# A change to a kernel

A Trainium2 kernel in raw Bass. Each change is traced through the code before it is run; then its result is given, and at the end why.

## The inputs

From the reference program:

~~~python
D_MODEL = 1024
BATCH = 1
SEQ = 1024
DEPTH = 1
DEC_BATCH = 8
DEC_SEQ = 1
PAST_LEN = 8192
PAGE_SIZE = 128
N_META = 16
MIX_WIDTH = D_MODEL
CONV_CH = MIX_WIDTH // 2
CONV_WIDTH = 3
RET_HEADS = 4
QK_DIM = (MIX_WIDTH // 2) // RET_HEADS
V_DIM = (MIX_WIDTH // 2) // RET_HEADS
RET_WIDTH = RET_HEADS * V_DIM
CHUNK = 128
D_FF = 4 * D_MODEL
ROPE_BASE = 10000.0
EPS = 1e-6
IN_WIDTHS = (CONV_CH, CONV_CH, CONV_CH, RET_HEADS * QK_DIM, RET_HEADS * QK_DIM, RET_WIDTH, RET_WIDTH)
IN_TOTAL = sum(IN_WIDTHS)
SPLITS = tuple(int(s) for s in np.cumsum(IN_WIDTHS)[:-1])
kernel_name = "hymba_conv_retention_decode_step"
_drawn_inputs = setup_inputs
def setup_inputs(seed: int = 0) -> dict:
    key = jax.random.key(seed)
    ks = jax.random.split(key, 16)
    f32 = jnp.float32
    return {
        "x_prompt": jax.random.normal(ks[0], (BATCH, SEQ, D_MODEL), f32),
        "x_sample": jax.random.normal(ks[1], (DEC_BATCH, DEC_SEQ, D_MODEL), f32),
        "cache_conv": jax.random.normal(ks[2], (DEPTH, DEC_BATCH, CONV_WIDTH - 1, CONV_CH), f32),
        "state_ret": 0.5 * jax.random.normal(ks[3], (DEPTH, DEC_BATCH, RET_HEADS, QK_DIM, V_DIM), f32),
        "meta_tokens": jax.random.normal(ks[4], (N_META, D_MODEL), f32),
        "norm_mix": 1.0 + 0.02 * jax.random.normal(ks[5], (DEPTH, D_MODEL), f32),
        "w_in": jax.random.normal(ks[6], (DEPTH, D_MODEL, IN_TOTAL), f32) * D_MODEL ** -0.5,
        "conv_w": jax.random.normal(ks[7], (DEPTH, CONV_WIDTH, CONV_CH), f32) * CONV_WIDTH ** -0.5,
        "w_out": jax.random.normal(ks[8], (DEPTH, MIX_WIDTH, D_MODEL), f32) * MIX_WIDTH ** -0.5,
        "norm_mlp": 1.0 + 0.02 * jax.random.normal(ks[9], (DEPTH, D_MODEL), f32),
        "w_up": jax.random.normal(ks[10], (DEPTH, D_MODEL, D_FF), f32) * D_MODEL ** -0.5,
        "w_down": jax.random.normal(ks[11], (DEPTH, D_FF, D_MODEL), f32) * D_FF ** -0.5,
        "norm_final": 1.0 + 0.02 * jax.random.normal(ks[12], (D_MODEL,), f32),
    }
def setup_inputs(seed=0):
    import zlib
    import numpy as np
    out = dict(_drawn_inputs(seed))
    spreads = {}
    factors = {'norm_mlp': 3.573, 'norm_final': 2.859}
    for name, (base, spread) in spreads.items():
        noise = np.random.default_rng([zlib.crc32(name.encode()), seed]).standard_normal(out[name].shape)
        drawn = base * np.exp(spread * noise) if base else spread * noise
        out[name] = __import__('jax').numpy.asarray(drawn.astype(out[name].dtype))
    for name, factor in factors.items():
        out[name] = (out[name] * factor).astype(out[name].dtype)
    return out
~~~

## The kernel

This version passes the check below. Parts that the changes do not touch are left out, as marked.

~~~python
from contextlib import ExitStack
import concourse.bass as bass
import numpy as np
from concourse import mybir
from concourse.alu_op_type import AluOpType as ALU
F32 = mybir.dt.float32
F32R = mybir.dt.float32r
ACT = mybir.ActivationFunctionType
P = 128
D = 1024
META = 16
SEQ = 1024
SAMPLES = 8
# ... lines 14 to 18 left out
KT = D // P
PROMPT = META + SEQ
COLS = PROMPT + SAMPLES
XT = -(-COLS // P)
LAST = COLS - (XT - 1) * P
CHUNKS = XT - 1
SQ = 32
NT = 3
TW = (COLS - META) // NT
START = [META + TW * t for t in range(NT)]
INUNITS = 6
CH = D // 2
# ... lines 31 to 42 left out
TQ = HALF // 2
# ... lines 44 to 48 left out
BANK = (0, 1, 0, 1, 2, 1, 2)
# ... lines 50 to 101 left out
def program(nc, io):
    ctx = ExitStack()
    with ctx:
        place = [16512]
        def at(name, shape, dt, offset):
            return nc.alloc_sbuf_tensor_at(name, [P, *shape], dt, offset=offset)
        def region(size):
            here = place[0]
            place[0] = here + -(-size // 32) * 32
            assert place[0] <= 229344, place[0]
            return here
        def sem(name):
            return ctx.enter_context(nc.semaphore(name))
        W4 = 4 * COLS
# ... lines 116 to 127 left out
        q_rot = at("q_rot", [COLS], F32, o + XT * CH * 4 + W4)
# ... lines 129 to 135 left out
        w = region(4 * 4096)
        w_raw = at("w_raw", [4, 1024], F32, w)
        w2 = region(4 * 4096)
        w_both = at("w_both", [2, 2, 1024], F32R, w2)
        w_hi, w_lo = w_both[:, :, 0, :], w_both[:, :, 1, :]
        rstd_at = region(W4)
        rstd_b = at("rstd_b", [COLS], F32, rstd_at)
        t = region(3 * W4 + XT * P * 4 + 2 * 4096)
        x_raw = at("x_raw", [3, D], F32, t)
        cu = at("cu", [COLS], F32, t)
        u_n = at("u_n", [COLS], F32, t + W4)
        o_tok = at("o_tok", [CHUNKS, P], F32, t + 2 * W4)
        q_dec = at("q_dec", [COLS], F32, t + 2 * W4 + XT * P * 4)
        state = at("state", [SAMPLES, P], F32, t + 3 * W4 + XT * P * 4)
        v_bc = at("v_bc", [SAMPLES, P], F32, t + 3 * W4 + XT * P * 4 + 4096)
        r1, r2 = region(8 * (START[0] + TW)), region(8 * (START[0] + TW))
        rot1 = at("rot1", [2, START[0] + TW], F32, r1)
        rot2 = at("rot2", [2, START[0] + TW], F32, r2)
        prm_raw = at("prm_raw", [P], F32, r2)
        c_rows = at("c_rows", [CH], F32, r1)
        x_blk = [at(f"x_blk{i}", [KT, 4, SQ], F32, t + 3 * W4 + XT * P * 4 + 4096 * i) for i in range(2)]
        k_tok = at("k_tok", [CHUNKS, P], F32, w + 3 * 4096)
        kA_sq = at("kA_sq", [SQ + CH], F32, t + 2 * W4)
        kB_sq = at("kB_sq", [CH], F32, t + 2 * W4 + 4 * (SQ + CH))
        S = at("S", [P], F32, region(512))
        mask = at("mask", [HEADS, P], F32, region(2048))
        dec = at("dec", [HEADS, P], F32, region(2048))
        hsc = at("hsc", [HEADS, 8], F32, region(128))
        ident_at = region(512)
# ... lines 165 to 175 stand in the diff
        s_msk = at("s_msk", [2, P], F32, spare)
        v_tail = at("v_tail", [P], F32, spare + 1024)
        k_meta = at("k_meta", [P], F32, spare + 1536)
        smp = region(128)
        o_smp, sq_smp, std_smp, r_smp = (at(n, [SAMPLES], F32, smp + 32 * i) for i, n in enumerate(("o_smp", "sq_smp", "std_smp", "r_smp")))
# ... lines 181 to 226 left out
        ssq_p, eps_p = small[:, 98:99], small[:, 99:100]
# ... lines 228 to 235 left out
        h_dram = nc.dram_tensor("h_dram", (P, KT, COLS - META), F32, kind="Internal").ap()
        s_dram = nc.dram_tensor("s_dram", (COLS - META,), F32, kind="Internal").ap()
        rx_dram = nc.dram_tensor("rx_dram", (COLS,), F32, kind="Internal").ap()
        r_dram = nc.dram_tensor("r_dram", (COLS - META,), F32, kind="Internal").ap()
        kA_dram = nc.dram_tensor("kA_dram", (P, SQ + CH), F32, kind="Internal").ap()
        kB_dram = nc.dram_tensor("kB_dram", (P, CH), F32, kind="Internal").ap()
        o_dram = nc.dram_tensor("o_dram", (P, CHUNKS * P), F32, kind="Internal").ap()
        m_dram = nc.dram_tensor("m_dram", (UNITS, P, 7, HALF), F32, kind="Internal").ap()
        pair = [ctx.enter_context(nc.psum_tensor(f"pair{i}", [P, 2, 512], F32)) for i in range(4)]
# ... lines 245 to 250 stand in the diff
        ident_in, norm_in, prm_in, tab_in = sem("ident_in"), sem("norm_in"), sem("prm_in"), sem("tab_in")
        vs_out, state_in = sem("vs_out"), sem("state_in")
        sq_moved, kB_moved = sem("sq_moved"), sem("kB_moved")
        state_out, S_out, conv_out = sem("state_out"), sem("S_out"), sem("conv_out")
        y_stored = [sem(f"y_stored{i}") for i in range(4)]
# ... lines 256 to 262 left out
        rot_added, q_ready, u_ready, gate_ready = sem("rot_added"), sem("q_ready"), sem("u_ready"), sem("gate_ready")
        conv_done = sem("conv_done")
        score_done, masked, ktok_ready = sem("score_done"), sem("masked"), sem("ktok_ready")
        turned = sem("turned")
        o_done, o_read, Sinc_done, S_ready = sem("o_done"), sem("o_read"), sem("Sinc_done"), sem("S_ready")
        std_ready, o_normed, yT_done, y_ready = sem("std_ready"), sem("o_normed"), sem("yT_done"), sem("y_ready")
        ksmp_ready, state_dec, state_new = sem("ksmp_ready"), sem("state_dec"), sem("state_new")
        smp_done, smp_read = sem("smp_done"), sem("smp_read")
        silu_done, vtail_ready = sem("silu_done"), sem("vtail_ready")
# ... lines 272 to 667 left out
        def _(act):
# ... lines 669 to 676 left out
            def x_high(i, halves=(0, 1)):
# ... lines 678 to 682 left out
                for hf in halves:
                    act.wait_ge(xT_done, 2 * min(i, BLK[0]) + hf + 1)
                    src = XT_B[i % 2][hf][:, :].rearrange("p (k c) -> p k c", c=P)[:, :, 0:rows_of(i)]
                    if i == XT - 1:
                        s.activation(x_end[:, 4 * hf:4 * hf + 4, 0:LAST], src, ACT.Copy)
                        s.activation(x_end[:, 4 * hf:4 * hf + 4, LAST:32], src[:, :, 0:32 - LAST], ACT.Copy)
                        for c0, c1, r0 in ENDS:
                            ins = s.activation(x_hi[:, 4 * hf:4 * hf + 4, c0:c1], src[:, :, r0:r0 + c1 - c0], ACT.Copy)
                    else:
                        ins = s.activation(x_hi[:, 4 * hf:4 * hf + 4, c0:c1], src, ACT.Copy)
                    ins.then_inc(xhi_done, 1)
            for i in range(XT):
# ... lines 695 to 697 left out
                if i == 0:
                    x_high(0, (0,))
                    act.wait_ge(prm_t, 1)
                    s.activation(prm[:, 0:KT], SMP_B[:, 0:KT], ACT.Copy).then_inc(prm_ready, 1)
                    act.wait_ge(prm_ready, 1)
                    for k in range(KT):
# ... lines 704 to 706 left out
                        s.activation(wv_hi[:, k, :], unit(k // 2, 2)[:, k % 2, :], ACT.Copy, scale=prm[:, GMIX + k:GMIX + k + 1]).then_inc(w_high, 1)
                    act.wait_ge(prm_t, 2)
                    s.activation(prm[:, KT:PROWS], SMP_B[:, KT:PROWS], ACT.Copy).then_inc(prm_ready, 1)
# ... lines 710 to 720 left out
            s.activation(r_rows[0:XT, :], SMP_B[0:XT, 0:P], ACT.Copy).then_inc(prm_ready, 1)
            act.wait_ge(prm_ready, 3)
            act.dma_start(rx_dram[META:PROMPT].rearrange("(c p) -> c p", p=P), r_rows[0:CHUNKS, :]).then_inc(rx_moved, 16)
            for c0, c1, r0 in ENDS:
                act.dma_start(rx_dram[c0:c1].unsqueeze(0), r_rows[CHUNKS:XT, r0:r0 + c1 - c0]).then_inc(rx_moved, 16)
# ... lines 726 to 728 left out
            act.dma_start(rstd_b[:, :], rx_dram[0:COLS].unsqueeze(0).to_broadcast([P, COLS])).then_inc(rx_moved, 16)
            act.wait_ge(main_read, G_IN)
            act.dma_start(io["v_smp"], v[META:LAST, XT - 1, :]).then_inc(vs_out, 16)
            def retention(h, step):
                if step > 0:
                    c = step - 1
                    act.wait_ge(o_done, CHUNKS * h + c + 1)
                    s.activation(o_tok[:, c, :], O_B[:, 0:P], ACT.Copy)
                    s.activation(O_B[:, P:2 * P], O_B[:, 0:P], ACT.Square, accum_out=ms_o[:, c:c + 1]).then_inc(o_read, 1)
                    act.wait_ge(o_read, CHUNKS * h + c + 1)
                if step in (-1, 2):
                    c0, src = (0, kA_sq[:, SQ:SQ + CH]) if step < 0 else (4, kB_sq[:, :])
                    if step < 0:
                        wait_alone(act, sq_moved, MOVED0 + 176 * h + 96)
                        s.activation(k_meta[0:META, :], k_meta[0:META, :], ACT.Copy,
# ... lines 744 to 746 left out
                    s.activation(k_tok[:, c0:c0 + 4, :].rearrange("p c (b s) -> p b c s", s=SQ), src.rearrange("p (b c s) -> p b c s", b=4, s=SQ), ACT.Copy,
                                 scale=hsc[:, bass.ds(h, 1), KDEC:KDEC + 1].rearrange("p a b -> p (a b)")).then_inc(ktok_ready, 1)
            def y_high(parts, l):
                c0, c1 = cols(l)
                for k0, k1 in parts:
                    ins = s.activation(y_hi[:, k0:k1, l, :], y_raw[:, k0:k1, c0:c1], ACT.Copy)
                ins.then_inc(yhi_done, 1)
            def head(h, last):
                for n in range(INUNITS):
                    if n + 1 < INUNITS or not last:
# ... lines 757 to 760 left out
                    for t in range(NT):
# ... lines 762 to 764 left out
                        if j == 4:
                            act.wait_ge(rot_added, 6 * h + 3)
                            s.activation(k_smp, k_rot[:, PROMPT:COLS], ACT.Copy, scale=SCALE).then_inc(ksmp_ready, 1)
                            s.activation(v_tail[0:META, :].unsqueeze(1), v[0:META, XT - 1:XT, bass.ds(h * P, P)], ACT.Copy).then_inc(vtail_ready, 1)
                        if j == 5:
                            wait_alone(act, state_in, 32 * h + 32)
                            s.activation(state[:, :, :], state[:, :, :], ACT.Copy,
                                         scale=hsc[:, bass.ds(h, 1), GAM:GAM + 1].rearrange("p a b -> p (a b)")).then_inc(state_dec, 1)
# ... lines 773 to 789 stand in the diff
                            wait_alone(act, main_read, G_HEAD * h + (G_IN + j + 1))
                            yg = y_raw[:, bass.ds(4 + h, 1), a0:a1]
                            s.activation(yg, yg, ACT.Silu).then_inc(silu_done, 1)
                if last:
                    most, rest = ((0, HEADS - 1), (HEADS, KT)), ((HEADS - 1, HEADS),)
# ... lines 795 to 805 left out
            s.activation(c_rows[0:2 + SAMPLES, :], SMP_B[0:2 + SAMPLES, :], ACT.Copy).then_inc(crows_ready, 1)
            act.wait_ge(crows_ready, 1)
            act.dma_start(io["new_conv_prompt"][0, 0, :, :], c_rows[0:2, :]).then_inc(conv_out, 16)
            act.dma_start(io["new_conv_sample"][0, :, 1, :], c_rows[2:2 + SAMPLES, :]).then_inc(conv_out, 16)
# ... lines 810 to 817 left out
            def first_block(k):
                if k:
                    act.wait_ge(t1_done, k)
                s.activation(b_one[:, :], hid_half(k, 0), ACT.Copy, scale=gain_at(k)).then_inc(one_done, 1)
            def op_split(i, k):
# ... lines 823 to 830 left out
                if i in (1, 4):
                    s.activation(b_hi[i][:, k, :], src, ACT.Copy).then_inc(op_high[i], 1)
                else:
                    s.activation(b_hi[i][:, k, :], src, ACT.Copy, scale=gain_at(n)).then_inc(op_high[i], 1)
            def block_split(i):
# ... lines 836 to 838 left out
                s.activation(b_hi[i][:, :, :], hid[:, n0:n0 + 4, META:META + HALF], ACT.Copy).then_inc(op_high[i], 1)
            def std_rows(t):
# ... lines 841 to 843 left out
                s.activation(std_row[t][0:1, :, :], pair[3][0:1, :, 0:TQ], ACT.Sqrt, scale=1.0 / D, bias=eps[0:1, :]).then_inc(std2_done, 1)
# ... lines 845 to 849 left out
            def up_split(u, i):
# ... lines 851 to 858 left out
                s.activation(up_hi[i][:, :, :], up_source(u, i), ACT.Copy).then_inc(up_high, 1)
# ... lines 860 to 949 left out
            for q, (b, n, ts) in enumerate(DN):
                for i in range(7):
                    if b < BLOCKS - 1 and 7 * n + i in MID_HIGH[b > 0]:
                        mid_split(7 * (b + 1) + MID_HIGH[b > 0][7 * n + i])
                    if b == 0 and i == 0:
                        act.wait_ge(dn_done, 7 * q + 1)
                        s.activation(a1[:, n, :].rearrange("p (t c) -> p t c", c=TQ), pair[BANK[0]][:, :, 0:TQ], ACT.Copy).then_inc(a1_copied, 1)
# ... lines 957 to 986 left out
        def _(dve):
            d = nc.vector
            def low(slot, dst_slot, high_count, lo=w_lo, hi=w_hi):
                dve.wait_ge(w_high, high_count)
                d.tensor_tensor(lo[:, dst_slot, :], w_raw[:, slot, :], hi[:, dst_slot, :], ALU.subtract).then_inc(w_ready, 1)
            dve.sem_inc(y_ready, 2)
            d.memset(eps, EPS).then_inc(const_set, 1)
            d.memset(ones[:, :], 1.0).then_inc(const_set, 1)
            d.memset(rstd_x[:, XT - 1:XT], 0.0).then_inc(const_set, 1)
            def read_v(i):
# ... lines 997 to 1000 left out
                if i == XT - 1:
                    d.tensor_copy(vt[0:rows, :], MAIN[i % 3][32:32 + rows, :]).then_inc(pack_ready, 1)
                    dve.wait_ge(pack_ready, 3)
                    d.tensor_tensor(vt[0:rows, :], src, vt[0:rows, :], ALU.add).then_inc(pack_ready, 1)
                    dve.wait_ge(pack_ready, 4)
                    src = vt[0:rows, :]
                d.tensor_scalar(v[0:rows, i, :], src, rstd_x[0:rows, i:i + 1], None, ALU.mult).then_inc(main_read, 1)
            def row_rms(i):
                rows = rows_of(i)
# ... lines 1010 to 1015 stand in the diff
                    dve.wait_ge(xhi_done, 2 * i + 2)
                    d.tensor_tensor(x_lo[:, :, c0:c1], hid[:, :, c0:c1], x_hi[:, :, c0:c1], ALU.subtract).then_inc(xlo_done, 2)
                    return
                for hf in halves:
                    dve.wait_ge(xhi_done, 2 * i + hf + 1)
                    src = XT_B[i % 2][hf][:, :].rearrange("p (k c) -> p k c", c=P)[:, :, 0:rows_of(i)]
                    if i == XT - 1:
                        d.tensor_tensor(x_end[:, 4 * hf:4 * hf + 4, 32:32 + LAST], src, x_end[:, 4 * hf:4 * hf + 4, 0:LAST], ALU.subtract).then_inc(pack_ready, 1)
                        for c0, c1, r0 in ENDS:
                            ins = d.tensor_tensor(x_lo[:, 4 * hf:4 * hf + 4, c0:c1], src[:, :, r0:r0 + c1 - c0], x_hi[:, 4 * hf:4 * hf + 4, c0:c1], ALU.subtract)
                    else:
                        ins = d.tensor_tensor(x_lo[:, 4 * hf:4 * hf + 4, c0:c1], src, x_hi[:, 4 * hf:4 * hf + 4, c0:c1], ALU.subtract)
                    ins.then_inc(xlo_done, 1)
# ... lines 1029 to 1032 left out
            for i in range(XT):
                if i > 1:
                    x_low(i)
                if i == 0:
                    x_low(0, (0,))
                    for k in range(KT):
# ... lines 1039 to 1041 left out
                        d.scalar_tensor_tensor(out=wv_lo[:, k, :], in0=unit(k // 2, 2)[:, k % 2, :], scalar=prm[:, GMIX + k:GMIX + k + 1],
                                               in1=wv_hi[:, k, :], op0=ALU.mult, op1=ALU.subtract).then_inc(w_ready, 1)
# ... lines 1044 to 1047 left out
                    row_rms(i - 1)
                if i + 1 in BLK:
                    x_turn(i + 1)
            row_rms(XT - 1)
            read_v(XT - 2)
# ... lines 1053 to 1059 stand in the diff
                    dve.wait_ge(S_out, 16 * h + 16)
                    d.tensor_copy(S[:, :], S_B[:, 0:P]).then_inc(S_ready, 1)
                elif step > 0:
                    dve.wait_ge(Sinc_done, 9 * h + step + 1)
                    dve.wait_ge(S_ready, 9 * h + step)
                    d.scalar_tensor_tensor(out=S[:, :], in0=S[:, :], scalar=hsc[:, bass.ds(h, 1), GAMP:GAMP + 1].rearrange("p a b -> p (a b)"),
                                           in1=S_B[:, 0:P], op0=ALU.mult, op1=ALU.add).then_inc(S_ready, 1)
                if 0 <= step < CHUNKS:
                    dve.wait_ge(score_done, CHUNKS * h + step + 1)
                    d.tensor_tensor(s_msk[:, step % 2, :].unsqueeze(1), SC_B[:, 0:P].unsqueeze(1), mask[:, bass.ds(h, 1), :], ALU.mult).then_inc(masked, 1)
            def y_low(parts, l, count):
                c0, c1 = cols(l)
                dve.wait_ge(yhi_done, count)
                for k0, k1 in parts:
                    d.tensor_tensor(y_lo[:, k0:k1, c0:c1], y_raw[:, k0:k1, c0:c1], y_hi[:, k0:k1, l, :], ALU.subtract).then_inc(ylo_done, 1)
            def head(h, last):
                own = [0]
                def mine(ins):
                    own[0] += 1
                    ins.then_inc(dve_own, 1)
                    dve.wait_ge(dve_own, OWN * h + own[0])
                most, rest = ((0, HEADS - 1), (HEADS, KT)), ((HEADS - 1, HEADS),)
                for n in range(INUNITS):
                    for t in range(NT):
# ... lines 1084 to 1091 left out
                        if j == 13:
                            dve.wait_ge(std_ready, h + 1)
                            mine(d.reciprocal(rstd_o[:, 0:CHUNKS], std_o[:, 0:CHUNKS]))
                            d.tensor_tensor(o_tok[:, :, :], o_tok[:, :, :], rstd_o[:, 0:CHUNKS].unsqueeze(2).to_broadcast([P, CHUNKS, P]), ALU.mult).then_inc(o_normed, 1)
                            if not last:
# ... lines 1097 to 1109 stand in the diff
                                d.tensor_tensor(yr, yb.unsqueeze(1), yr, ALU.mult).then_inc(y_ready, 1)
                        if last and j == 17:
                            y_low(most, 0, 1)
                            y_low(rest, 0, 2)
                        dve.wait_ge(main_done, G_HEAD * h + (G_IN + j + 1))
                        if n < 2:
                            sl = j % 2
                            if j >= 2:
                                dve.wait_ge(rot_added, 6 * h + (j - 1))
                            d.tensor_tensor(rot1[:, sl, 0:w], pb[:, 0:w], cosr[:, a0:a1], ALU.mult)
                            d.tensor_tensor(rot2[0:64, sl, 0:w], pb[64:128, 0:w], sinr[64:128, a0:a1], ALU.mult)
                            d.tensor_tensor(rot2[64:128, sl, 0:w], pb[0:64, 0:w], sinr[0:64, a0:a1], ALU.mult).then_inc(main_read, 1)
# ... lines 1122 to 1125 left out
                            if j == 4:
                                d.transpose(kB_sq[:, :].rearrange("p (j c s) -> p c j s", j=4, s=SQ),
                                            k_rot[:, META + CH:PROMPT].rearrange("p (c j s) -> p c j s", j=4, s=SQ)).then_inc(turned, 1)
                        elif n == 2:
                            d.tensor_tensor(u_n[:, a0:a1], pb[:, 0:w], rstd_b[:, a0:a1], ALU.mult).then_inc(main_read, 1)
                        elif n == 3:
                            dve.wait_ge(u_ready, 3 * h + t + 1)
                            d.tensor_tensor(cu[:, a0:a1], pb[:, 0:w], u_n[:, a0:a1], ALU.mult).then_inc(main_read, 1)
                        elif n == 4:
                            d.tensor_tensor(y_raw[:, bass.ds(4 + h, 1), a0:a1], pb[:, 0:TW].unsqueeze(1), rstd_b[:, a0:a1].unsqueeze(1), ALU.mult).then_inc(main_read, 1)
                        else:
                            if t == 0:
                                dve.wait_ge(gate_ready, h + 1)
                            yb = y_raw[:, bass.ds(h, 1), a0:a1]
                            d.tensor_tensor(yb, pb[:, 0:TW].unsqueeze(1), yb, ALU.mult).then_inc(main_read, 1)
                        if chunk_step(2 * j + 1) is not None:
# ... lines 1142 to 1154 stand in the diff
                            def cache(r):
                                rows_ = prm[:, CACHE:PROWS].rearrange("p (b r c) -> p r c b", b=SAMPLES, r=2)
                                return rows_[:, r, bass.ds(h, 1), :]
                            dve.wait_ge(main_read, G_HEAD * h + (G_IN + j + 1))
                            yp = y_raw[:, bass.ds(h, 1), META:PROMPT]
                            ys = y_raw[:, bass.ds(h, 1), PROMPT:COLS]
                            def cucols(c0, c1):
                                return cu[:, c0:c1].unsqueeze(1)
                            d.tensor_scalar(yp, cucols(META - 2, PROMPT - 2), cw(0), None, ALU.mult)
                            mine(d.tensor_scalar(ys, cache(0), cw(0), None, ALU.mult))
                            d.scalar_tensor_tensor(out=yp, in0=cucols(META - 1, PROMPT - 1), scalar=cw(1), in1=yp, op0=ALU.mult, op1=ALU.add)
                            mine(d.scalar_tensor_tensor(out=ys, in0=cache(1), scalar=cw(1), in1=ys, op0=ALU.mult, op1=ALU.add))
                            d.tensor_copy(c_tail[:, bass.ds(h, 1), :], cucols(PROMPT - 2, COLS)).then_inc(ctail_done, 1)
                            d.scalar_tensor_tensor(out=yp, in0=cucols(META, PROMPT), scalar=cw(2), in1=yp, op0=ALU.mult, op1=ALU.add)
                            d.scalar_tensor_tensor(out=ys, in0=cucols(PROMPT, COLS), scalar=cw(2), in1=ys, op0=ALU.mult, op1=ALU.add).then_inc(conv_done, 1)
                if not last:
                    wait_alone(dve, sq_moved, MOVED0 + 176 * h + 176)
                    yr = y_raw[:, bass.ds(4 + h, 1), META:PROMPT].rearrange("p o (c b s) -> p (o c) b s", b=4, s=SQ)
                    d.tensor_tensor(yr, cu[:, 0:CHUNKS * P].rearrange("p (b c s) -> p c b s", b=4, s=SQ), yr, ALU.mult).then_inc(y_ready, 2)
                if last:
                    y_low(most, 1, 3)
                    y_low(rest, 1, 4)
                assert own[0] == OWN
# ... lines 1178 to 1182 left out
            def out_read(j):
# ... lines 1184 to 1187 left out
                d.tensor_tensor(hc, bank[j % 6][:, 0:TW], hc, ALU.add).then_inc(h_done, 1)
            def square_sum(gi):
# ... lines 1190 to 1193 left out
                d.tensor_tensor(ssq_h[:, l, :], ssq_h[:, l, :], h_sq[:, :], ALU.add).then_inc(ssq_done, 1)
            def combine(j, k):
                h11, h12, h21, h22 = hid_half(k, 0), hid_half(k, 1), hid_half(k + 4, 0), hid_half(k + 4, 1)
                if j == 1:
# ... lines 1198 to 1200 left out
                    d.scalar_tensor_tensor(out=h12, in0=h12, scalar=gain_at(k), in1=b_one[:, :], op0=ALU.mult, op1=ALU.subtract).then_inc(t1_done, 1)
                elif j == 2:
# ... lines 1203 to 1205 left out
                    d.scalar_tensor_tensor(out=h12, in0=h22, scalar=gain_at(k + 4), in1=h12, op0=ALU.mult, op1=ALU.subtract).then_inc(t2_done, 1)
                elif j == 3:
                    dve.wait_ge(t2_done, k + 1)
                    dve.wait_ge(one_done, k + 1)
                    d.scalar_tensor_tensor(out=h11, in0=h11, scalar=gain_at(k), in1=h12, op0=ALU.mult, op1=ALU.subtract).then_inc(t3_done, 1)
                else:
# ... lines 1212 to 1215 left out
                    d.scalar_tensor_tensor(out=h21, in0=h21, scalar=gain_at(k + 4), in1=h12, op0=ALU.mult, op1=ALU.subtract).then_inc(t4_done, 1)
            def op_rest(i, k):
# ... lines 1218 to 1220 left out
                if i in (1, 4):
                    if i == 4:
                        dve.wait_ge(conv_out, 48)
                    d.tensor_tensor(b_lo[i][:, k, :], src, b_hi[i][:, k, :], ALU.subtract).then_inc(op_low[i], 1)
                else:
                    d.scalar_tensor_tensor(out=b_lo[i][:, k, :], in0=src, scalar=gain_at(n), in1=b_hi[i][:, k, :], op0=ALU.mult, op1=ALU.subtract).then_inc(op_low[i], 1)
            def block_rest(i):
                dve.wait_ge(op_high[i], 1)
                n0 = 0 if i == 3 else 4
                d.tensor_tensor(b_lo[i][:, :, :], hid[:, n0:n0 + 4, META:META + HALF], b_hi[i][:, :, :], ALU.subtract).then_inc(op_low[i], 1)
# ... lines 1231 to 1375 left out
            def final_norm(i, part=None):
# ... lines 1377 to 1389 left out
                elif part < 2:
                    f0, f1 = CH * part, CH * part + CH
                    ins = d.scalar_tensor_tensor(out=y_out[i % 4][0:rows, f0:f1], in0=final_bank(i)[0:rows, part, :], scalar=rstd_f[0:rows, j:j + 1],
# ... lines 1393 to 1453 left out
        def _(pe):
            m_ = nc.tensor
            def three(out, pairs, waits=None, middle=None):
                for i, (sh, sl, mh, ml) in enumerate(pairs):
# ... lines 1458 to 1461 left out
                    ins = m_.matmul(out, sl, mh, start=False, stop=i == len(pairs) - 1)
# ... lines 1463 to 1465 left out
            def transposes(i, ks=range(KT)):
# ... lines 1467 to 1471 left out
                for k in ks:
# ... lines 1473 to 1476 left out
                    ins = m_.transpose(XT_B[i % 2][k // 4][:, P * (k % 4):P * (k % 4) + rows], x_raw[0:rows, i % 3, P * k:P * k + P], ident[0:rows, 0:rows])
                    if k % 4 == 3:
                        ins.then_inc(xT_done, 1)
            def v_rows(i):
# ... lines 1481 to 1485 left out
                if i == XT - 1:
# ... lines 1487 to 1489 left out
                    for k in range(KT):
                        ins = m_.matmul(MAIN[i % 3][0:LAST, :], x_end[:, k, 0:LAST], wv_lo[:, k, :], start=False, stop=k == KT - 1, skip_group_check=True)
                    ins.then_inc(main_done, 1)
                    return
                out = MAIN[i % 3][:, :]
                if i == 0:
                    for k in range(KT):
                        if k == 1:
                            transposes(0, range(4, KT))
                        if k == KT - 2:
                            pe.wait_ge(prm_in, 48)
                            m_.transpose(SMP_B[:, 0:PROWS], prm_raw[0:PROWS, :], ident[0:PROWS, 0:PROWS]).then_inc(prm_t, 1)
# ... lines 1502 to 1510 left out
                else:
                    for k in range(KT):
                        m_.matmul(out, x_hi[:, k, c0:c1], wv_hi[:, k, :], start=k == 0, stop=False)
                        m_.matmul(out, x_lo[:, k, c0:c1], wv_hi[:, k, :], start=False, stop=False)
                        if k < KT - 1:
                            m_.matmul(out, x_hi[:, k, c0:c1], wv_lo[:, k, :], start=False, stop=False)
                m_.matmul(out, x_hi[:, KT - 1, c0:c1], wv_lo[:, KT - 1, :], start=False, stop=True).then_inc(main_done, 1)
            def keep_warm(n):
                for _ in range(n):
                    m_.matmul(MAIN[2][:, 0:P], ones[:, :], ones[:, :], start=True, stop=True)
# ... lines 1521 to 1525 left out
            m_.transpose(SMP_B[:, 0:KT], prm_raw[0:KT, :], ident[0:KT, 0:KT]).then_inc(prm_t, 1)
            keep_warm(WARM[1])
            for i in range(XT):
# ... lines 1529 to 1531 left out
                if i == XT - 2:
                    pe.wait_ge(rstdx_done, XT)
                    m_.transpose(SMP_B[0:XT, 0:P], rstd_x, ident[:, :]).then_inc(prm_t, 1)
# ... lines 1535 to 1537 left out
            def retention(h, step):
                if step == 0:
                    pe.wait_ge(ktok_ready, 2 * h + 1)
                    wait_alone(pe, vtail_ready, h + 1)
                    m_.matmul(S_B[:, 0:P], k_meta[0:META, :], v_tail[0:META, :], start=True, stop=True).then_inc(Sinc_done, 1)
                elif step > 0:
# ... lines 1544 to 1550 stand in the diff
                    m_.matmul(O_B[:, 0:P], s_msk[:, c % 2, :], vc, start=True, stop=False)
                    m_.matmul(O_B[:, 0:P], q_dec[:, c0:c0 + P], S[:, :], start=False, stop=True).then_inc(o_done, 1)
                    if c == 4:
                        wait_alone(pe, ktok_ready, 2 * h + 2)
                    m_.matmul(S_B[:, 0:P], k_tok[:, c, :], vc, start=True, stop=True).then_inc(Sinc_done, 1)
                if 0 <= step < CHUNKS:
# ... lines 1557 to 1560 left out
                    m_.matmul(SC_B[:, 0:P], k_rot[:, c0:c0 + P], q_dec[:, c0:c0 + P], start=True, stop=True).then_inc(score_done, 1)
            def head(h, last):
                for n in range(INUNITS):
                    pe.wait_ge(w_ready, INUNITS * h + (U_IN + n + 1))
                    for t in range(NT):
                        j = NT * n + t
                        a0, a1 = unit_cols(n, t)
                        pe.wait_ge(main_read, G_HEAD * h + (G_IN + j - 2))
                        middle = None
# ... lines 1570 to 1587 stand in the diff
                                ins = m_.transpose((SC_B, KT_B)[c // 4][:, P * (c % 4):P * (c % 4) + P], o_tok[:, c, :], ident[:, :])
                                if c % 4 == 3:
                                    ins.then_inc(yT_done, 1)
            with pe.Fori(0, HEADS - 1) as h:
                head(h, False)
            head(HEADS - 1, True)
            pe.wait_ge(ctail_done, HEADS)
            pe.wait_ge(smp_read, 2 * HEADS)
            for h in range(HEADS):
                ins = m_.transpose(SMP_B[0:2 + SAMPLES, P * h:P * h + P], c_tail[:, h, :], ident[:, :])
            ins.then_inc(ctailT_done, 1)
            def out_tile(j):
# ... lines 1600 to 1604 left out
                elif j == 3:
                    pe.wait_ge(o_read, CHUNKS * HEADS)
# ... lines 1607 to 1611 left out
                for idx, k in enumerate(K_ORDER):
# ... lines 1613 to 1616 left out
                    m_.matmul(to, sh, mh, start=idx == 0, stop=False)
                    m_.matmul(to, sh, ml, start=False, stop=False)
                    ins = m_.matmul(to, sl, mh, start=False, stop=idx == KT - 1)
                ins.then_inc(main_done, 1)
            def row_sums(t):
# ... lines 1622 to 1625 left out
                for l in range(2):
                    ins = m_.matmul(pair[3][:, l, 0:TQ], ones[:, :], ssq_h[:, l, TQ * t:TQ * t + TQ], start=True, stop=True)
                ins.then_inc(sum_done, 1)
            for j in range(TILES):
                out_tile(j)
            def product(to, shs, sls, mhs, mls, i):
                last = len(mhs) - 1
                more = not STARTS[i]
                for k in range(len(mhs)):
                    m_.matmul(to, shs[k], mhs[k], start=STARTS[i] and k == 0, stop=False, skip_group_check=more)
                    m_.matmul(to, shs[k], mls[k], start=False, stop=False, skip_group_check=more)
                    ins = m_.matmul(to, sls[k], mhs[k], start=False, stop=k == last, skip_group_check=more)
                return ins
            for q in range(UNITS):
                for i in range(7):
# ... lines 1641 to 1662 left out
                    for t in range(2):
                        ins = product(pair[BANK[i]][:, t, 0:TQ], [up_hi[i][:, k, :] for k in range(4)], [up_lo[i][:, k, :] for k in range(4)],
# ... lines 1665 to 1668 left out
            def final_transposes(i, fs=range(KT), early=False):
# ... lines 1670 to 1684 left out
                for f in fs:
                    src = rest_f[:, f, :] if l is None else acc(f % 4, 2 * (f // 4) + l)[:, c0:c1]
                    ins = m_.transpose(final_bank(i)[0:final_rows(i), f // 4, P * (f % 4):P * (f % 4) + P], src, ident[:, :])
                ins.then_inc(fT_done, 1)
            for q, (b, n, ts) in enumerate(DN):
                wi = q if q < NW else q - 3
                for i in range(7):
# ... lines 1692 to 1708 left out
                    for t in ts:
                        c0, c1 = dn_cols(ts) if len(ts) == 1 else (TQ * t, TQ * t + TQ)
                        ins = product(half_bank(i)[:, 0:c1 - c0] if len(ts) == 1 else pair[BANK[i]][:, t, 0:TQ], [dn_hi[wn][i][:, k, :] for k in range(2)], [dn_lo[wn][i][:, k, :] for k in range(2)],
# ... lines 1712 to 1773 left out
~~~

## The check

Each version is built for the chip and then run in the instruction-level simulator with its race detector on. The run must end, and the outputs must be finite and agree with the reference within bounds. A version can fail by a data race, a semaphore race, a deadlock, NaN or inf, wrong values, a read of memory that it has not written, or a refusal by the build. The simulator fills memory that was never written with NaN and refuses most reads of bytes that still belong to an earlier tile.

## Change 1, to the kernel above

~~~diff
--- before.py
+++ after.py
@@ -165,11 +165,17 @@
         ident = at("ident", [P], F32, ident_at)
         ones = at("ones", [P], F32, region(512))
         prm = at("prm", [PROWS], F32, region(4 * PROWS))
-        small = at("small", [104], F32, region(416))
+        small_at = region(416)
+        small = at("small", [104], F32, small_at)
         eps = small[:, 0:1]
         ssq_x, std_x, rstd_x = small[:, 1:10], small[:, 10:19], small[:, 19:28]
         ms_o, std_o, rstd_o = small[:, 28:38], small[:, 38:48], small[:, 48:58]
         k_smp = small[:, 58:66]
+        fold = small[0:2 * SAMPLES, 88:88 + SAMPLES]
+        q_ext = at("q_ext", [2 * SAMPLES], F32R, small_at + 4 * 72)
+        s_hi = at("s_hi", [SAMPLES, P], F32R, r1)
+        o_ext = at("o_ext", [P], F32, r1 + 4096)
+        s_lo = at("s_lo", [SAMPLES, P], F32R, t + 3 * W4 + XT * P * 4 + 4096)
         ssq_f, std_f, rstd_f = small[:, 96:98], small[:, 100:102], small[:, 102:104]
         c_tail = at("c_tail", [HEADS, 2 + SAMPLES], F32, region(160))
         spare = region(2048)
@@ -245,6 +251,7 @@
         bank = [pair[i // 2][:, i % 2, :] for i in range(8)]
         MAIN = bank[0:3]
         O_B, SC_B, KT_B, S_B, SMP_B = bank[3:8]
+        QS_B = pair[2]
         XT_B = [(bank[3], bank[4]), (bank[5], bank[6])]
         x_in, x_half, wv_first = [sem(f"x_in{i}") for i in range(3)], sem("x_half"), sem("wv_first")
         raw_in = [sem(f"raw_in{i}") for i in range(4)]
@@ -773,17 +780,20 @@
                         if chunk_step(2 * j + 1) is not None:
                             retention(h, chunk_step(2 * j + 1))
                         if j == 11:
-                            act.wait_ge(state_new, h + 1)
+                            act.wait_ge(state_new, 2 * h + 1)
                             act.dma_start(io["new_ret_sample"][0, :, bass.ds(h, 1), :, :].rearrange("b h d e -> d (b h) e"), state[:, :, :]).then_inc(state_out, 16)
-                        if j == 12:
-                            act.wait_ge(smp_done, 2 * h + 1)
+                            act.wait_ge(rot_added, 6 * h + 6)
+                            s.activation(s_hi[:, :, :], state[:, :, :], ACT.Copy).then_inc(state_dec, 1)
+                        if j == 15:
+                            act.wait_ge(smp_done, 3 * h + 2)
                             s.activation(o_smp[:, :], SMP_B[:, 0:SAMPLES], ACT.Copy)
                             s.activation(sq_smp[:, :], SMP_B[:, 0:SAMPLES], ACT.Square).then_inc(smp_read, 1)
+                        if j == 12:
                             s.activation(std_o[:, 0:CHUNKS], ms_o[:, 0:CHUNKS], ACT.Sqrt, scale=1.0 / DK, bias=eps).then_inc(std_ready, 1)
                             act.wait_ge(S_ready, 9 * h + 9)
                             act.dma_start(io["new_ret_prompt"][0, 0, bass.ds(h, 1), :, :].rearrange("h d e -> (h d) e"), S[:, :]).then_inc(S_out, 16)
-                        if j == 13:
-                            act.wait_ge(smp_done, 2 * h + 2)
+                        if j == 16:
+                            act.wait_ge(smp_done, 3 * h + 3)
                             s.activation(std_smp[:, :], SMP_B[:, SAMPLES:2 * SAMPLES], ACT.Sqrt, scale=1.0 / DK, bias=eps).then_inc(smp_read, 1)
                         if n == 4:
                             a0, a1 = narrow(t)
@@ -1010,6 +1020,7 @@
                 dve.wait_ge(stdx_done, i + 1)
                 d.reciprocal(rstd_x[0:rows, i:i + 1], std_x[0:rows, i:i + 1]).then_inc(rstdx_done, 1)
             dve.wait_ge(ident_in, 16)
+            d.tensor_tensor(fold, ident[0:2 * SAMPLES, 0:SAMPLES], ident[0:2 * SAMPLES, SAMPLES:2 * SAMPLES], ALU.add)
             def x_low(i, halves=(0, 1)):
                 c0, c1 = tok(i)
                 if i in BLK:
@@ -1053,7 +1064,7 @@
             low(0, 0, U_IN + 1)
             read_v(XT - 1)
             dve.wait_ge(rope_ready, 1)
-            OWN = 5
+            OWN = 5 + 1 + 7
             def retention(h, step):
                 if step == 0:
                     dve.wait_ge(Sinc_done, 9 * h + 1)
@@ -1097,13 +1108,27 @@
                                 dve.wait_ge(o_normed, h + 1)
                                 d.transpose(u_n[:, 0:CHUNKS * P].rearrange("p (j c s) -> p c j s", j=4, s=SQ),
                                             o_tok[:, :, :].rearrange("p c (j s) -> p c j s", s=SQ)).then_inc(turned, 1)
-                        if j == 15:
+                        if j == 14:
+                            dve.wait_ge(smp_done, 3 * h + 1)
+                            for b in range(SAMPLES):
+                                part = QS_B[0:2 * SAMPLES, b // 4, P * (b % 4):P * (b % 4) + P]
+                                if b == 0:
+                                    mine(d.tensor_scalar(o_ext[0:2 * SAMPLES, :], part, fold[:, b:b + 1], None, ALU.mult))
+                                else:
+                                    ins = d.scalar_tensor_tensor(out=o_ext[0:2 * SAMPLES, :], in0=part, scalar=fold[:, b:b + 1], in1=o_ext[0:2 * SAMPLES, :], op0=ALU.mult, op1=ALU.add)
+                                    if b < SAMPLES - 1:
+                                        mine(ins)
+                            ins.then_inc(masked, 1)
+                        if j == 16:
                             dve.wait_ge(smp_read, 2 * h + 2)
                             mine(d.reciprocal(r_smp[:, :], std_smp[:, :]))
                             mine(d.tensor_tensor(o_smp[:, :], o_smp[:, :], r_smp[:, :], ALU.mult))
                             dve.wait_ge(silu_done, 3 * h + 3)
                             ys = y_raw[:, bass.ds(4 + h, 1), PROMPT:COLS]
                             d.tensor_tensor(ys, o_smp[:, :].unsqueeze(1), ys, ALU.mult)
+                        if j == 15:
+                            if last:
+                                dve.wait_ge(silu_done, 3 * h + 3)
                             for i, yb in enumerate((SC_B, KT_B) if last else ()):
                                 dve.wait_ge(yT_done, i + 1)
                                 yr = y_raw[:, bass.ds(4 + h, 1), META + CH * i:META + CH * i + CH]
@@ -1142,13 +1167,20 @@
                             retention(h, chunk_step(2 * j + 1))
                         if 7 <= j < 11:
                             if j == 7:
-                                dve.wait_ge(state_dec, h + 1)
+                                dve.wait_ge(state_dec, 2 * h + 1)
                                 dve.wait_ge(state_in, 32 * h + 32)
                                 dve.wait_ge(ksmp_ready, h + 1)
                             for b in (2 * j - 14, 2 * j - 13):
                                 last_b = d.scalar_tensor_tensor(out=state[:, b, :], in0=v_bc[:, b, :], scalar=k_smp[:, b:b + 1], in1=state[:, b, :], op0=ALU.mult, op1=ALU.add)
                             if j == 10:
                                 last_b.then_inc(state_new, 1)
+                        if j == 12:
+                            dve.wait_ge(rot_added, 6 * h + 6)
+                            qs = q_rot[:, PROMPT:COLS]
+                            mine(d.tensor_copy(q_ext[:, 0:SAMPLES], qs))
+                            d.tensor_tensor(q_ext[:, SAMPLES:2 * SAMPLES], qs, q_ext[:, 0:SAMPLES], ALU.subtract)
+                            dve.wait_ge(state_dec, 2 * h + 2)
+                            d.tensor_tensor(s_lo[:, :, :], state[:, :, :], s_hi[:, :, :], ALU.subtract).then_inc(state_new, 1)
                         if j == 11:
                             def cw(r):
                                 return prm[:, bass.ds(h + (CW + 4 * r), 1)]
@@ -1544,7 +1576,7 @@
                     c = step - 1
                     c0 = META + P * c
                     vc = v[:, c, bass.ds(h * P, P)]
-                    pe.wait_ge(masked, CHUNKS * h + c + 1)
+                    pe.wait_ge(masked, 9 * h + c + 1)
                     pe.wait_ge(S_ready, 9 * h + c + 1)
                     if c:
                         pe.wait_ge(o_read, CHUNKS * h + c)
@@ -1570,18 +1602,25 @@
                         if chunk_step(2 * j) is not None:
                             def middle():
                                 retention(h, chunk_step(2 * j))
+                        if j == 13:
+                            def middle():
+                                pe.wait_ge(state_new, 2 * h + 2)
+                                for hb in range(2):
+                                    m_.matmul(QS_B[0:2 * SAMPLES, hb, :], q_ext[:, :], s_hi[:, 4 * hb:4 * hb + 4, :].rearrange("p b e -> p (b e)"),
+                                              start=True, stop=False, skip_group_check=True)
+                                    ins = m_.matmul(QS_B[0:SAMPLES, hb, :], q_ext[:, 0:SAMPLES], s_lo[:, 4 * hb:4 * hb + 4, :].rearrange("p b e -> p (b e)"),
+                                                    start=False, stop=True, skip_group_check=True)
+                                ins.then_inc(smp_done, 1)
+                        if j == 15:
+                            def middle():
+                                pe.wait_ge(smp_read, 2 * h + 1)
+                                m_.matmul(SMP_B[:, SAMPLES:2 * SAMPLES], ones[:, :], sq_smp[:, :], start=True, stop=True).then_inc(smp_done, 1)
                         three(MAIN[t][:, 0:a1 - a0], w_pairs(n % 2, x_hi, x_lo, a0, a1), middle=middle).then_inc(main_done, 1)
                         if chunk_step(2 * j + 1) is not None:
                             retention(h, chunk_step(2 * j + 1))
-                        if j == 12:
-                            pe.wait_ge(state_new, h + 1)
-                            pe.wait_ge(rot_added, 6 * h + 6)
-                            for b in range(SAMPLES):
-                                ins = m_.matmul(SMP_B[:, b:b + 1], state[:, b, :], q_rot[:, PROMPT + b:PROMPT + b + 1], start=True, stop=True)
-                            ins.then_inc(smp_done, 1)
-                        if j == 13:
-                            pe.wait_ge(smp_read, 2 * h + 1)
-                            m_.matmul(SMP_B[:, SAMPLES:2 * SAMPLES], ones[:, :], sq_smp[:, :], start=True, stop=True).then_inc(smp_done, 1)
+                        if j == 14:
+                            pe.wait_ge(masked, 9 * h + 9)
+                            m_.matmul(SMP_B[:, 0:SAMPLES], o_ext[0:2 * SAMPLES, :], fold, start=True, stop=True).then_inc(smp_done, 1)
                         if j == 14 and last:
                             pe.wait_ge(o_normed, h + 1)
                             for c in range(CHUNKS):
~~~

### Trace

1. Diff in order.
   - `small` gets a named offset. New: `fold` = floats 88..95 on 16 partitions, `q_ext` = floats 72..87, `s_hi` at `r1`, `o_ext` at `r1 + 4096`, `s_lo` at the bytes of `v_bc`.
   - `QS_B = pair[2]`.
   - ACT: `state_new` wait becomes 2h+1, `s_hi` copy at j=11 with a second `state_dec`, `SMP_B` reads move to j=15 and j=16.
   - DVE: `fold` set once, `OWN` = 13, fold loop at j=14, sample normalisation at j=16, last-head `yr` loop stays at j=15, `state_dec` wait 2h+1, `q_ext`/`s_lo` at j=12.
   - PE: `masked` wait 9h+c+1, QS matmuls in the middle of j=13, square sum in the middle of j=15, fold matmul after j=14.

2. Sizes. COLS = 1048, XT = 9, CHUNKS = 8, TW = 344, W4 = 4192. `r1` and `r2` each hold 8·360 = 2880 bytes, a multiple of 32, so `r2` = r1+2880 and the pair ends at r1+5760. `s_hi` is 8·128·4 = 4096 bytes and spills into `r2`; `o_ext` takes 4096..4608. Both stay inside the pair. `q_ext` ends at float 88, `fold` at 96, where `ssq_f` starts; `k_smp` ends at 66. Lines 181 to 226 are left out, so other names in floats 72..95 cannot be excluded, but no printed one is there.

3. Does `s_hi` overwrite rotation products still being read? ACT writes after `rot_added >= 6h+6`, which is all six adds of the head (k in n=0, q in n=1). DVE writes `rot1` again at j=0 of head h+1, having passed `smp_done >= 3h+1` at j=14, which the PE raises on the last QS matmul. `o_ext` is at r2+1216..1728 and overlaps `rot2` slot 0 (0..1440). Its PE reader raises `smp_done` 3h+2; DVE at j=16 waits `smp_read >= 2h+2`, which follows `smp_done` 3h+3. Both directions are ordered. `c_rows`, late in `r1`, is written by ACT after the same chain.

4. Does `s_lo` clash with `v_bc`? DVE reads `v_bc` at j=7..10 and writes `s_lo` at j=12, on one FIFO engine, with `state_new`, `state_dec` round trips between. The reload of `v_bc` for head h+1 lies in left-out lines. The old PE read of `state` at j=12 also needed a guard before its reload, and both loads count into `state_in` (32 per head). Whether that guard still covers `s_lo` depends on an unseen line; no printed line shows a fault.

5. Banks. `pair[2]` is banks 4 and 5, so `SC_B` and `KT_B`. Last score of the head is step 7; PE step 8 waits `masked` 9h+8, after DVE read it. ACT at j=12 needs `S_ready` 9h+9, so retention ends by sub-step 25 and the j=13 `middle` replaces nothing. DVE reads QS at j=14; PE waits `masked` 9h+9 before the fold matmul and therefore before the last head's transposes into the same banks and before the next head's scores. PE writes only `MAIN` banks meanwhile. No collision.

6. Arithmetic. First QS matmul: M=16, N=512, start over rows 0..15 of bank hb. Second: M=8, start=False, columns already marked written in that quadrant, so rows 0..7 add q_hi·s_lo and rows 8..15 keep q_lo·s_hi. The Trainium skill's PSUM page gives that accumulate rule per quadrant and column. `fold[p,m]` is 1 for p=m or p=m+8. For b=0 the product is stored, b=1..7 add rows b and b+8 from columns 128b. With b=5: bank 5, columns 128..255. The final matmul sums p over `fold`, giving out[e,b] = (hi·hi+hi·lo)+(lo·hi). The layout matches the former `SMP_B[:, b]`. K=16, N=8, fp32, legal.

7. DVE dependences within the engine. The vector page warns that a same-engine read after write needs a semaphore. `q_ext` hi goes through `mine` before the subtract. `o_ext` b=0 and b=1..6 go through `mine`; b=7 raises `masked`. `fold` is written long before, with many later self waits. Count: 1 (j=12) + 1 (reciprocal at j=13) + 7 (j=14) + 2 (j=16) + 2 (convolution) = 13 = `OWN`; the assert holds. Each instruction has at most one PSUM tensor input, and the SBUF inputs start at partition 0.

8. Counts. `state_new`: 2h+1 at j=10, 2h+2 at j=12. `state_dec`: 2h+1 at j=5, 2h+2 at j=11. `masked`: eight scores and one extra. For h=0, c=7: wait 8. For h=1, c=0: wait 10, first mask of head 1. For h=3, final: 36. `smp_done` three per head, `smp_read` two per head, so the tail wait 2·HEADS is right. Each has one incrementing engine in the printed code.

9. Is there a cycle? ACT j=11 needs DVE j=10. DVE j=12 needs ACT j=11. PE j=13 middle needs DVE j=12 and, at its start, `main_read` through j=10. DVE j=14, before its own main wait, needs PE j=13. PE after j=14 needs that. ACT j=15 needs the PE fold; PE j=15 middle needs ACT j=15; ACT j=16 needs it; DVE j=16 needs ACT j=16. In the last head DVE j=15 needs `silu_done` from ACT j=14 and `yT_done` from PE j=14. Every edge points back. No printed loop closes.

10. In the last head the sample write `ys` now follows the `y_ready` increments of the `yr` loop. Could ACT's `y_high` read stale sample columns? They lie in l=1. The DVE counts fix the order most-0, rest-0, most-1, rest-1. Rest-0 needs `y_raw` row 3 up to column 532, inside t=1 (360..704), so its data is complete only with the `main_read` of j=16, which DVE raises after `ys`. ACT's most-1 follows in its FIFO. The actual waits are in lines 795 to 805; the data they must already protect puts `ys` first. In other heads `ys` still precedes the `y_ready` at the end of the head.

11. `SMP_B`: the PE square sum waits `smp_read` 2h+1, raised on the second ACT read, and writes columns 8..15 of bank 7 only then. `q_rot` is read by DVE at j=12 after `rot_added` 6h+6, and its next writer depends on later DVE `main_read` values.

12. Weighing: no printed line yields a fault. The riskiest new access is `s_lo` over `v_bc`, whose reload guard is unseen; on the printed side the `state_new`, `state_dec` round trip and `smp_done` 3h+1 close its write and read. Next is the late `ys`, closed by the `main_read` of j=16. The forecast is a pass, with doubt left for the unseen reload and for `small` aliases.

Verdict before the run: it passes the check (chance of passing: 73 in 100).

### Result

The version passed the check. It also gave the right result on a Trainium2 chip.

## Why change 1 passed

A near version failed with a data race:

~~~text
RaceCondition: Single-core race (core 0)
READ(y_raw_53) without proper synchronization with prior op WRITE(y_raw_53) which is Activation instruction #200, but this READ is only synchronized with Activation instructions through #198.
Prior Instruction I-3018 : ACT Activation out=[dt.float32@y_raw_53_set+7352:[[8384, 128], [1, 344]]] in=[dt.float32@y_raw_53_set+7352:[[8384, 128], [1, 344]], 0, 1, 0] func=ActivationFunctionType.Silu  update:S[silu_done]++1
[cut]
~~~

From that version to this one:

~~~diff
--- before.py
+++ after.py
@@ -1128,4 +1128,6 @@
                             d.tensor_tensor(ys, o_smp[:, :].unsqueeze(1), ys, ALU.mult)
                         if j == 15:
+                            if last:
+                                dve.wait_ge(silu_done, 3 * h + 3)
                             for i, yb in enumerate((SC_B, KT_B) if last else ()):
                                 dve.wait_ge(yT_done, i + 1)
~~~

The easiest place to break it was the last head's gate product at `j == 15`: `d.tensor_tensor(yr, yb.unsqueeze(1), yr, ALU.mult)` reads and overwrites the row of `y_raw` on which ACT runs `s.activation(yg, yg, ACT.Silu)`. Before the change, `dve.wait_ge(silu_done, 3 * h + 3)` stood in the `j == 15` block, ahead of the loop, and covered it. The change moves that wait with the sample product to `j == 16`, so it adds a second one under `if last:`.

The near version lacks exactly that line. The message names Silu #200 at offset 7352 = 7·1048 + 16, width 344: row 4 + 3, columns 16 to 360, the first third. The unnamed reader is likely the first `yr`, columns 16 to 528. It knew ACT only through #198. `yT_done` comes from PE transposes of `o_tok`, which wait for `o_normed`, not for Silu.

With h = 3 the wait asks for 12, all three thirds. It cannot hang: the last Silu needs `main_read` of j = 14, which DVE raises earlier. The rule, ordering a read after another engine's write by a semaphore, is the message's and the Trainium skill's ("Trainium Architecture — The Big Picture"). The chip run was right.

The trace in hindsight. The forecast was right, but the trace did not single out the deciding line. Step 9 names "needs silu_done from ACT j=14" only as an edge in a deadlock search; no step asks what orders the `yr` loop after Silu once the sample block has moved. Steps 3, 5, 7 and 8 close the scratch, bank, same-engine and count risks, and their numbers recount correctly. Step 4 (the reload of `v_bc`), step 2 (aliases in `small`), part of step 10 and the end of step 11 rested on left-out lines; step 5's "retention ends by sub-step 25" is an inference, since `chunk_step` is not printed. The pass settles these doubts for the checker, and the chip run gave the right result.

To carry over. When a block holding a semaphore wait moves later in one engine's stream, list every access left at the old place that relied on that wait, and find the line that now orders each one, the last-iteration branch included.
